# A change to a kernel

A Trainium2 kernel in raw Bass. Each change is traced through the code before it is run; then its result is given, and at the end why.

## The inputs

From the reference program:

~~~python
D_MODEL = 1024
BATCH = 1
SEQ = 128
DEPTH = 2
DEC_BATCH = 1
DEC_SEQ = 256
PAST_LEN = 128
GRID_W = 64
BRANCH_W = 512
N_BRANCH = 4
H_A = 4
DH_A = 128
MLSTM_CHUNK = 128
H_B = 8
DH_B = 64
NA_ROWS = 8
NA_COLS = 16
NA_QCB = 16
NA_KSPAN = 32
H_C = 8
KV_C = 2
DH_C = 64
SWA_WINDOW = 128
SWA_BLK = 128
H_D = 4
DH_D = 64
QBLK = 128
N_GROUPS = 4
EXP_PER_GROUP = 4
N_EXPERTS = N_GROUPS * EXP_PER_GROUP
TOP_K_INNER = 2
D_EXPERT = 256
ROPE_BASE = 10000.0
EPS = 1e-6
IN_SPLITS = (H_A * DH_A, H_A * DH_A, H_A * DH_A, H_A * DH_A, 2 * H_A, 2 * H_A,
             H_B * DH_B, H_B * DH_B, H_B * DH_B,
             H_C * DH_C, KV_C * DH_C, KV_C * DH_C,
             H_D * 2 * DH_D, H_D * 2 * DH_D, H_D * 2 * DH_D,
             N_BRANCH * D_MODEL)
N_IN = sum(IN_SPLITS)
kernel_name = 'hybrid_diffusion_trunk_step'
F32 = jnp.float32
~~~

The reference program's inputs, by name, type and shape:

~~~text
x_prompt: float32 [1, 128, 1024]
x_sample: float32 [1, 256, 1024]
cache_nat_k: float32 [1, 2, 128, 8, 64]
cache_nat_v: float32 [1, 2, 128, 8, 64]
cache_swa_k: float32 [1, 2, 128, 2, 64]
cache_swa_v: float32 [1, 2, 128, 2, 64]
cache_diff_k: float32 [1, 2, 128, 4, 128]
cache_diff_v: float32 [1, 2, 128, 4, 128]
state_mlstm_C: float32 [1, 2, 2, 4, 128, 128]
state_mlstm_n: float32 [1, 2, 2, 4, 128]
state_mlstm_m: float32 [1, 2, 2, 4]
c: float32 [1, 1024]
c_ctx: float32 [1024]
norm_mix: float32 [2, 1024]
norm_ffn: float32 [2, 1024]
norm_final: float32 [1024]
w_mod: float32 [2, 1024, 6144]
b_mod: float32 [2, 6144]
w_in: float32 [2, 1024, 10000]
mlstm_i_bias: float32 [2, 2, 4]
mlstm_f_bias: float32 [2, 2, 4]
mlstm_norm: float32 [2, 512]
nat_rpb: float32 [2, 8, 15, 31]
swa_sink: float32 [2, 8]
diff_lq1: float32 [2, 64]
diff_lk1: float32 [2, 64]
diff_lq2: float32 [2, 64]
diff_lk2: float32 [2, 64]
diff_subln: float32 [2, 128]
w_branch: float32 [2, 4, 512, 1024]
w_out: float32 [2, 1024, 1024]
router_group: float32 [2, 1024, 4]
router_expert: float32 [2, 1024, 16]
w_exp_gate: float32 [2, 16, 1024, 256]
w_exp_up: float32 [2, 16, 1024, 256]
w_exp_down: float32 [2, 16, 256, 1024]
~~~

## The kernel

This version passes the check below. Parts that the changes do not touch are left out, as marked.

~~~python
from contextlib import ExitStack
import numpy as np
import concourse.bass as bass
from concourse import mybir
F32 = mybir.dt.float32
F32R = mybir.dt.float32r
ALU = mybir.AluOpType
ACT = mybir.ActivationFunctionType
AX = mybir.AxisListType.X
P = 128
D = 1024
DEPTH = 2
T_LAT, T_CTX, PAST = 256, 128, 128
TILES = (T_LAT + T_CTX) // P
# ... lines 15 to 20 left out
KD = D // P
EPS = 1e-6
NEG = -1e30
CHUNKS = [("proj", s, 512, 4) for s in ("Aq", "Ak", "Av", "Ao", "Cq")]
# ... lines 25 to 30 left out
CHUNK_NO = {c[1] if c[0] == "proj" else c[:2]: i for i, c in enumerate(CHUNKS)}
GEMM = []
for _c, (_kind, _arg, _w, _nu) in enumerate(CHUNKS):
    GEMM += [(_c, _i, _nu) for _i in range(_nu)]
NG = len(GEMM)
FIRST_UNIT = {}
# ... lines 37 to 39 left out
LAST_UNIT = {c: FIRST_UNIT[c] + CHUNKS[c][3] - 1 for c in FIRST_UNIT}
GRP = 4
NT = GRP + (TILES * P - GRP) // P
OVER = NT - GRP
UNITS = [(_e, _u) for _e in (0, 1) for _u in range(4)] + [(0, 4), (0, 5)]
# ... lines 45 to 50 left out
UT = len(UNITS)
NMOD = 6 * KD
MQ = 4
# ... lines 54 to 57 left out
AU = [(ty, t, j) for ty in "BCD" for t in range(TILES) for j in range(4)]
ROPE = [("C", "q", 0), ("C", "q", 1), ("C", "k", 0), ("C", "k", 2), ("C", "k", 1),
        ("D", "q", 0), ("D", "q", 1), ("D", "k", 0), ("D", "k", 1)]
# ... lines 61 to 66 stand in the diff
        after[g] += steps
    put(0, ("dma", "stateC"))
# ... lines 69 to 100 left out
    for at, r in zip(ROPE_AFTER, ROPE):
# ... lines 102 to 125 left out
    for c in range(4):
        put(FIRST_UNIT[CHUNK_NO["branch", (3, 1)]], ("mt", c))
# ... lines 128 to 136 stand in the diff
    branch3 = steps.index(("gemm", FIRST_UNIT[CHUNK_NO["branch", (3, 0)]]))
    assert d_done < NG
# ... lines 139 to 145 stand in the diff
assert set(TP_NO) == set(TP)
STREAM = [s for s in SCHEDULE if s[0] in ("mod", "gemm")]
NU = len(STREAM) + GRP * UT
RAW = 6
# ... lines 150 to 158 stand in the diff
_o = 0
# ... lines 160 to 163 left out
class Signal:
    def __init__(self, handle, name, per_layer, unit=1, credit=0):
        self.handle, self.name, self.per_layer, self.unit, self.credit, self.n = handle, name, per_layer, unit, credit, 0
    def of(self, instruction):
        instruction.then_inc(self.handle, self.unit)
        self.n += 1
    def at(self, layer, index):
        return self.handle, self.value(layer, index)
    def in_tile(self, layer, tile, per_tile, index):
        return self.handle, (layer * NT + tile) * per_tile + (index + 1 + self.credit)
    def value(self, layer, index):
        return (layer * self.per_layer + (index + 1 + self.credit)) * self.unit
def program(nc, a, out, counts):
    ctx = ExitStack()
    with ctx:
        def sb(name, shape, dt=F32):
            return ctx.enter_context(nc.sbuf_tensor(name, shape, dt))
        signals = {}
        def sg(name, unit=1, credit=0):
            h = ctx.enter_context(nc.semaphore(name))
            signals[name] = Signal(h, name, counts.get(name, 1000), unit, credit)
            return signals[name]
        raw = sb("raw", [P, RAW, 1024])
# ... lines 187 to 190 left out
        bhi0_at = (nc.sbuf_base + 31) // 32 * 32
# ... lines 192 to 200 left out
        qT = sb("qT", [P, 4, TILES * P])
        kT_at = (nc.sbuf_base + 31) // 32 * 32
        kT = sb("kT", [P, 4, TILES * P + PAST])
        ehi = nc.alloc_sbuf_tensor_at("ehi", [P, 2, TILES * P], F32R, offset=kT_at)
# ... lines 205 to 210 stand in the diff
        vc = sb("vc", [P, 512])
# ... lines 212 to 220 left out
        pcol = sb("pcol", [P, PCOLS])
        prow = sb("prow", [P, PROWS])
# ... lines 223 to 228 stand in the diff
        tri = sb("tri", [P, 2, P])
# ... lines 230 to 257 left out
        mrow = kdup[:, 0].rearrange("p a b n -> p (a b n)")
# ... lines 259 to 267 left out
        gact = sig[:, :, :].rearrange("p t n -> p (t n)")[:, TILES * DEXP:].rearrange("p (t n) -> p t n", t=TILES)
# ... lines 269 to 274 stand in the diff
        G = ctx.enter_context(nc.psum_tensor("G", [P, 3, 512], F32))
        S = ctx.enter_context(nc.psum_tensor("S", [P, 2, 512], F32))
        T = ctx.enter_context(nc.psum_tensor("T", [P, 2, 512], F32))
        O = ctx.enter_context(nc.psum_tensor("O", [P, 512], F32))
        w_in = [sg(f"w_in{i}", 16) for i in range(RAW)]
        w_more = [sg(f"w_more{i}", 16) for i in range(RING - RAW)]
# ... lines 281 to 284 left out
        ev_act = sg("ev_act")
# ... lines 286 to 291 stand in the diff
        hf_dve, hh_act, hl_dve = sg("hf_dve"), sg("hh_act"), sg("hl_dve")
# ... lines 293 to 299 stand in the diff
        mc_act, ct_dve, m_out = sg("mc_act"), sg("ct_dve"), sg("m_out", 16)
        ct_in = sg("ct_in", 16)
# ... lines 302 to 308 stand in the diff
        to_pe, th_act, tl_dve = sg("to_pe"), sg("th_act"), sg("tl_dve")
        lam_dve, lam_act = sg("lam_dve"), sg("lam_act")
        gt_pe, gr_act, g_out, g_in = sg("gt_pe"), sg("gr_act"), sg("g_out", 16), sg("g_in", 16)
        mt_pe, mh_act, ml_dve = sg("mt_pe"), sg("mh_act"), sg("ml_dve")
# ... lines 313 to 324 left out
        layer_end = sg("layer_end", credit=1)
# ... lines 326 to 338 left out
        def unit_done(g):
            c, i, n = GEMM[g]
            if i == n - 1:
                return tile_pe, TILES * c + TILES - 1
            return unit_pe, g - c
        def evacuated(c, t):
            if CHUNKS[c][0] in ("proj", "gate"):
                return ev_act, TILES * sum(CHUNKS[i][0] in ("proj", "gate") for i in range(c)) + t
            return ev_dve, TILES * sum(CHUNKS[i][0] not in ("proj", "gate") for i in range(c)) + t
# ... lines 348 to 358 left out
        def load_bias(act, l, b):
# ... lines 360 to 363 left out
            else:
                for m in range(2):
# ... lines 366 to 372 stand in the diff
            gl, el = rt[:, :, 0:4], rt[:, :, 4:20]
# ... lines 374 to 386 left out
            two, size, tiles, base, first, diff, slot = (rw[:, 1, 60:64], rw[:, 0, 60:64], rw[:, 0, 64:68], rw[:, 0, 68:72],
# ... lines 388 to 393 left out
            for t in range(TILES):
# ... lines 395 to 400 stand in the diff
                       gsel[:, t].unsqueeze(2).to_broadcast([P, 4, 4]), ALU.mult))
# ... lines 402 to 414 left out
            own(tt(sel2, sel2, b4(rw[:, :, 4:5]), ALU.mult))
# ... lines 416 to 421 stand in the diff
            own(V.tensor_scalar(tiles, tiles, 128.0, None, ALU.mult))
# ... lines 423 to 445 left out
        def _(sp):
            rows = a["tokens"]
            for dst, src in ((ident[:, :], a["ident"]), (tri[:, :, :], a["tri"]), (cmask[:, :, :], a["cmask"]),
# ... lines 449 to 454 stand in the diff
                gs = [None if s[0] == "mod" else s[1] for s in STREAM]
                def released(p):
# ... lines 457 to 463 stand in the diff
                    w_in[p % RAW].of(sp.dma_start(raw[:, p % RAW, :], a["units"][bass.ds(l * NU + p, 1), :, :]
# ... lines 465 to 467 left out
                for p in range(RAW):
                    released(p - RAW)
# ... lines 470 to 487 stand in the diff
                    elif s == ("experts",):
                        def expert_load(n, block):
                            r = n % RING
                            w = w_more[r] if r < RAW else w_in[r - RAW]
                            w.of(sp.dma_start(
                                expert_raw(n), a["units"][bass.ds(block + (l * NU + len(STREAM) + n % RAW), 1), :, :]
# ... lines 494 to 510 stand in the diff
                        def next_block(i, k, block):
                            for n in range(k * RAW, (k + 1) * RAW):
                                sp.wait_ge(*e_lo.in_tile(l, i, UT, n))
# ... lines 514 to 529 left out
            sp.wait_ge(layer_end.handle, DEPTH + 1)
            sp.dma_start(yacc[:, 0, :], a["norm_final"].partition_broadcast(P)).then_inc(fin_gain_in, 16)
            for t in range(TILES):
                sp.wait_ge(fin_y_dve, t + 1)
                sp.dma_start(out["tokens"][t], xn[:, t, :]).then_inc(fin_out, 16)
            sp.wait_ge(fin_out, 16 * TILES)
            for s, n in ((kv_out["B"], 2), (kv_out["C"], 2), (kv_out["D"], 2), (m_out, 6), (x_saved, 1), (g_out, 2)):
                sp.wait_ge(s.handle, 16 * n * DEPTH)
        @block.gpsimd
        def _(pool):
# ... lines 540 to 544 left out
            pool.memset(dummy[:, 0:1], 0.0).then_inc(lo_done.handle, RAW)
            pool.memset(dummy[:, 9:10], 0.0).then_inc(e_unit.handle, RAW)
            pool.memset(dummy[:, 10:11], 0.0).then_inc(e_lo.handle, RAW)
# ... lines 548 to 554 stand in the diff
                chain = [0]
                def need(s, i):
                    pool.wait_ge(s.handle, s.value(l, i))
                def own(ins):
                    pool_ord.of(ins)
                    chain[0] += 1
                    pool.wait_ge(*pool_ord.at(l, chain[0] - 1))
                def carry(c=0):
                    nc.gpsimd.tensor_tensor(dummy[:, c:c + 1], ones[:, 0:1], ones[:, 0:1], ALU.mult)
                def split(g):
                    pool.wait_ge(*hi_done.at(l, g))
                    k = g % CONV
                    lo_done.of(nc.gpsimd.tensor_tensor(wlo[:, k, :], raw[:, POS_OF[g] % RAW, :], whi[:, k, :].bitcast(F32),
                                                       ALU.subtract))
# ... lines 569 to 571 left out
                    return nc.gpsimd.tensor_tensor(dst, dst, cval[:, 0, 0:width], ALU.pow)
# ... lines 573 to 586 stand in the diff
# ... lines 587 to 643 left out
                    elif s == ("experts",):
# ... lines 645 to 647 left out
                        def rows_out(i):
# ... lines 649 to 651 left out
                            pool.wait_ge(y_out.handle, y_out.value(l, 0) + i * 16)
                            yo_free.of(nc.gpsimd.tensor_tensor(dummy[:, 12:13], ones[:, 0:1], ones[:, 0:1], ALU.mult))
                        def rows_in(i):
# ... lines 655 to 660 stand in the diff
# ... lines 661 to 676 left out
            nc.gpsimd.tensor_scalar(st[:, 0:3], st[:, 0:3], 1.0 / D, EPS, ALU.mult, ALU.add).then_inc(fin_rstd_pool, 1)
# ... lines 678 to 680 left out
        def _(act):
# ... lines 682 to 687 stand in the diff
                    act.wait_ge(s.handle, s.value(l, i))
                def own(ins):
                    act_ord.of(ins)
                    chain[0] += 1
                    act.wait_ge(*act_ord.at(l, chain[0] - 1))
                def split(g):
                    p = POS_OF[g]
                    w = w_in[p % RAW]
                    act.wait_ge(w.handle, w.value(l, p // RAW))
                    if g >= CONV:
                        need(*unit_done(g - CONV))
# ... lines 699 to 705 stand in the diff
                def rows_high(hf, i):
                    act.wait_ge(*q_t.in_tile(l, i, 2, hf))
# ... lines 708 to 714 left out
                def small_out(i, w):
                    act.wait_ge(*sp_pe.at(l, i))
                    sp_act.of(nc.scalar.activation(prob[0:w, 0, 0, :], O[0:w, 0:384], ACT.Copy))
                for s in SCHEDULE:
# ... lines 719 to 724 stand in the diff
                        for t in range(TILES):
                            if w == 1:
# ... lines 727 to 735 stand in the diff
                                                            .rearrange("p (t n) -> p t n", t=TILES), ACT.Copy))
# ... lines 737 to 745 left out
                    elif s[0] == "gemm":
# ... lines 747 to 751 left out
                        if i == n - 1 and kind in ("proj", "gate"):
                            for t in range(TILES):
# ... lines 754 to 764 left out
                                else:
# ... lines 766 to 768 left out
                                    if t == 0 and arg == "Bq":
                                        act.wait_ge(*rope_dve.at(l, 4))
# ... lines 771 to 811 left out
                    elif s == ("prepare",):
                        act.wait_ge(*par_in.at(l, 2))
                        smh_act.of(nc.scalar.activation(smhi[:, :, :], small[:, :, :], ACT.Copy))
                        act.wait_ge(*lam_dve.at(l, 0))
# ... lines 816 to 824 stand in the diff
# ... lines 825 to 829 left out
                    elif s[0] == "tp":
                        ty, w, j = s[1:]
                        i = TP_NO[ty, w, j]
                        act.wait_ge(*tp_pe.at(l, i))
# ... lines 834 to 890 left out
                    elif s[0] == "pv":
# ... lines 892 to 896 left out
                        else:
                            n = TYPES.index(ty)
                            if u == 12:
                                need(kv_out["B"], 1)
                                act.wait_ge(*rope_dve.at(l, 8))
# ... lines 902 to 904 left out
                    elif s == ("hn", 0):
                        act.wait_ge(*mh_dve.at(l, MU.index((1, 2))))
# ... lines 907 to 921 left out
                    elif s[0] == "mt":
                        c = s[1]
                        act.wait_ge(*mt_pe.at(l, c))
# ... lines 925 to 933 stand in the diff
                        rows_high(1, 0)
                    elif s == ("experts",):
                        def one_tile(i, last):
                            def tanh(e):
                                act.wait_ge(*e_unit.in_tile(l, i, UT, GATED[e]))
# ... lines 939 to 955 left out
                            act.wait_ge(*e_unit.in_tile(l, i, UT, UT - 1))
# ... lines 957 to 962 left out
            act.wait_ge(layer_end.handle, DEPTH + 1)
# ... lines 964 to 967 left out
        def _(pe):
            pe.wait_ge(const_in, 16 * NCONST)
# ... lines 970 to 975 stand in the diff
                    if i > passed.get(s.name, -1):
                        passed[s.name] = i
                        pe.wait_ge(s.handle, s.value(l, i))
                read = {b: None for b in ("S0", "S1", "T0", "T1", "O")}
                def free(*banks):
                    last = {}
                    for b in banks:
                        if read[b] is not None:
                            sgl, i = read[b]
                            last[sgl.name] = (sgl, max(i, last.get(sgl.name, (sgl, i))[1]))
                    for sgl, i in last.values():
                        need(sgl, i)
                def three(dst, st_hi, st_lo, mv_hi, mv_lo, start, stop):
# ... lines 989 to 998 stand in the diff
                        if j % MQ == 0:
                            free("O")
# ... lines 1001 to 1003 left out
                        for k in range(KD):
                            for q in range(MQ):
                                mm = nc.tensor.matmul(O[32 * q:32 * q + 32, c0:c0 + P], cond[:, k, :],
                                                      raw[:, MODPOS[j - MQ + 1 + q] % RAW, k * P:(k + 1) * P],
                                                      start=(k == 0), stop=(k == KD - 1))
# ... lines 1009 to 1022 stand in the diff
                            need(hf_dve, KD + c)
                            free(f"S{c % 2}")
                            for t in range(TILES):
                                mm = nc.tensor.transpose(S[:, c % 2, t * P:(t + 1) * P],
# ... lines 1027 to 1032 stand in the diff
                            free(f"T{c % 2}")
# ... lines 1034 to 1038 left out
                            if w and c:
# ... lines 1040 to 1045 stand in the diff
                        kind, arg, width, _ = CHUNKS[c]
# ... lines 1047 to 1071 left out
                    elif s == ("mgate",) or s == ("route",):
# ... lines 1073 to 1085 left out
                        if w == 16:
                            mg_pe.of(mm)
# ... lines 1088 to 1098 stand in the diff
                        for t in range(TILES):
# ... lines 1100 to 1251 left out
                    elif s[0] == "to":
# ... lines 1253 to 1255 left out
                        for t in range(TILES):
                            mm = nc.tensor.transpose(T[:, j % 2, t * P:(t + 1) * P],
                                                     slot["AD"[i] + "q"][:, t, j * P:(j + 1) * P], ident[:, :])
# ... lines 1259 to 1265 stand in the diff
                        read["T1"] = (gr_act, s[1])
# ... lines 1267 to 1276 left out
                    elif s == ("experts",):
                        def gate_up(i, e, u):
                            n = UNITS.index((e, u))
                            pe.wait_ge(*e_lo.in_tile(l, i, UT, n))
# ... lines 1281 to 1286 left out
                        def down(i, e, f):
                            n = UNITS.index((e, 4 + f))
                            pe.wait_ge(*e_lo.in_tile(l, i, UT, n))
# ... lines 1290 to 1303 left out
                        def turn(i):
                            pe.wait_ge(hs_in.handle, hs_in.value(l, 0) + (i - 1) * 16)
# ... lines 1306 to 1310 left out
                        def one_tile(i, last):
                            pe.wait_ge(*q_lo.in_tile(l, i, 2, 1))
                            for n, (e, u) in enumerate(UNITS):
# ... lines 1314 to 1323 left out
                                if n in TURN_HID:
# ... lines 1325 to 1331 stand in the diff
                        for hf in range(2):
                            for c in range(4):
                                for t in range(TILES):
                                    mm = nc.tensor.matmul((T[:, 1, :], G[:, 2, :])[hf][:, c * P:(c + 1) * P],
# ... lines 1336 to 1341 stand in the diff
                                                  start=(t == 0), stop=(t == TILES - 1))
# ... lines 1343 to 1347 left out
        def _(dve):
# ... lines 1349 to 1353 left out
            nc.vector.tensor_scalar(cond[:, :, :], cond_t, 0.5, None, ALU.mult).then_inc(cond_dve, 1)
            nc.vector.memset(dummy[:, 2:3], 0.0).then_inc(layer_end.handle, 1)
            nc.vector.memset(dummy[:, 4:5], 0.0).then_inc(e_hid.handle, 2)
# ... lines 1357 to 1362 stand in the diff
                    dve.wait_ge(s.handle, s.value(l, i))
                def own(*instructions):
                    for ins in instructions:
                        dve_ord.of(ins)
                        chain[0] += 1
                    dve.wait_ge(*dve_ord.at(l, chain[0] - 1))
                V = nc.vector
                def tt(o, i0, i1, op):
                    return V.tensor_tensor(o, i0, i1, op)
                def heads(ap):
# ... lines 1373 to 1378 stand in the diff
                def rows_low(hf, i):
                    dve.wait_ge(*q_hi.in_tile(l, i, 2, hf))
                    c4 = slice(4 * hf, 4 * hf + 4)
                    q_lo.of(tt(hlo[:, c4, 0:P], (T[:, 1, :], G[:, 2, :])[hf].rearrange("p (c n) -> p c n", c=4),
                               hhi[:, c4, 0:P].bitcast(F32), ALU.subtract))
                for s in SCHEDULE:
                    if s == ("prepare",):
# ... lines 1386 to 1392 left out
                        own(tt(lam[:, 5:6], lam[:, 4:5], row("lam", 0, 1), ALU.subtract))
# ... lines 1394 to 1413 stand in the diff
                        def low(c):
# ... lines 1415 to 1431 left out
                    elif s[0] == "gemm":
# ... lines 1433 to 1446 left out
                        if i == n - 1 and kind == "wout":
                            dve.wait_ge(*g_in.at(l, 1))
                            for t in range(TILES):
                                dve.wait_ge(*tile_pe.at(l, TILES * c + t))
                                if arg == 0:
                                    dve.wait_ge(*x_in.at(l, 0))
                                    dve.wait_ge(*ev_pool.at(l, pooled(CHUNK_NO["branch", (3, 1)], t)))
# ... lines 1454 to 1651 left out
# ... lines 1652 to 1658 stand in the diff
# ... lines 1659 to 1727 left out
def _stream(i):
    units = np.empty((DEPTH, NU, P, 1024), np.float32)
    o = {}
    at = 0
# ... lines 1732 to 1769 left out
def _layout(i):
# ... lines 1771 to 1774 left out
    pcol = np.concatenate([cols(i["norm_mix"]), cols(i["norm_ffn"]), cols(i["b_mod"]),
# ... lines 1776 to 1797 left out
    cond = np.zeros((P, KD, 32), np.float32)
# ... lines 1799 to 1831 left out
~~~

## The check

Each version is built for the chip and then run in the instruction-level simulator with its race detector on. The run must end, and the outputs must be finite and agree with the reference within bounds. A version can fail by a data race, a semaphore race, a deadlock, NaN or inf, wrong values, a read of memory that it has not written, or a refusal by the build. The simulator fills memory that was never written with NaN and refuses most reads of bytes that still belong to an earlier tile. The race detector takes semaphore waits and drains, with what follows from them, as order. Queue order serves between TensorE's matmuls and transposes, except in the row-tile case below; on another engine it does not order a compute instruction's write after an earlier compute instruction's read, whatever the distance. It also counts as data races, when nothing orders them, two engines on one PSUM bank and 32-partition quadrant, reads included; two matmuls from different row tiles of one tiling mode into one bank and quadrant; and two Pool instructions in which different Q7 cores both read or both write the same 16 partitions, the cores being counted from each operand's start partition. A wait on an engine's compute instruction covers its earlier compute instructions. Most reads of SBUF or PSUM bytes last written under another tensor's name are refused, padding included.

## Change 1, to the kernel above

~~~diff
--- before.py
+++ after.py
@@ -61,6 +61,8 @@
 ROPE_AFTER = (20, 21, 22, 22, 23, 43, 45, 47, 49)
 BIASED = [u for u, (ty, t, j) in enumerate(AU) if ty in "BC" and t < 2]
 SMALL = 36
+NEXT = 2 * KD
+assert DEPTH == 2
 def schedule():
     after = {g: [] for g in range(-1, NG)}
     def put(g, *steps):
@@ -128,9 +130,7 @@
     for c in range(4, 8):
         put(FIRST_UNIT[CHUNK_NO["wout", 0]] + 1, ("mt", c))
     put(max(d_done, LAST_UNIT[CHUNK_NO["gate", (3, 0)]]), ("dma", "loadX"))
-    steps = [("mod", j) for j in range(4)] + [("dma", "params")] + [("mod", j) for j in range(4, 8)]
-    steps += [("modv", 0), ("modt", 0)]
-    steps += [("mod", j) for j in range(8, 16)] + [("modv", 1), ("modt", 1), ("dma", "saveX"), ("norm", 0), ("prepare",)]
+    steps = [("dma", "params"), ("dma", "saveX"), ("norm", 0), ("prepare",)]
     for g in range(NG):
         steps.append(("gemm", g))
         steps += after[g]
@@ -139,7 +139,7 @@
     late = [s for s in steps[branch3:] if s in [("to", 1, i) for i in range(4)] or s in (("hn", 1), ("hr", 1)) or
             (s[0] in ("sc", "sn", "pt", "pv") and s[1] >= 24)]
     steps = steps[:branch3] + late + [s for s in steps[branch3:] if s not in late]
-    steps += [("norm", 1), ("route",), ("experts",), ("end",)]
+    steps += [("norm", 1)] + [("mod", j) for j in range(NEXT)] + [("route",), ("experts",), ("end",)]
     return steps
 SCHEDULE = schedule()
 TP_NO = {s[1:]: i for i, s in enumerate(s for s in SCHEDULE if s[0] == "tp")}
@@ -150,9 +150,11 @@
 RING = 2 * RAW
 CONV = 3
 NBLOCK = OVER * UT // RAW
-assert UT % RING == 0 and len(STREAM) % RAW == 0 and NG % CONV == 0 and UT % CONV == 0
+assert UT % RING == 0 and NG % CONV == 0 and UT % CONV == 0
 POS_OF = [p for p, s in enumerate(STREAM) if s[0] == "gemm"]
-MODPOS = [p for p, s in enumerate(STREAM) if s[0] == "mod"]
+MODPOS = {s[1]: p for p, s in enumerate(STREAM) if s[0] == "mod"}
+RINGN = len(STREAM) - NEXT
+assert all(MODPOS[j] == RINGN + j for j in range(NEXT))
 PC_NMIX, PC_NFFN, PC_BMOD, PC_N = 0, KD, 2 * KD, 2 * KD + NMOD
 PCOLS = PC_N + 2 * H_A
 ROWS = {}
@@ -205,6 +207,7 @@
         elo = nc.alloc_sbuf_tensor_at("elo", [P, 2, TILES * P], F32R, offset=kT_at + 4 * 2 * TILES * P)
         hn = nc.alloc_sbuf_tensor_at("hn", [P, TILES, ROW], F32, offset=bhi0_at)
         hs = nc.alloc_sbuf_tensor_at("hs", [P, ROW], F32, offset=bhi0_at + 4 * (TILES + 1) * D)
+        spare = nc.alloc_sbuf_tensor_at("spare", [P, 2, D], F32, offset=bhi0_at + 4 * (TILES + 1) * D)
         yo = nc.alloc_sbuf_tensor_at("yo", [P, D], F32, offset=pB_at)
         h_sorted = nc.dram_tensor("h_sorted", (NT * P, ROW), F32, kind="Internal").ap()
         y_sorted = nc.dram_tensor("y_sorted", (NT * P, D), F32, kind="Internal").ap()
@@ -223,6 +226,7 @@
         cT = sb("cT", [P, 2 * H_A, DH_A])
         modc = sb("modc", [P, 6, KD, 2])
         acol = sb("acol", [P, KD, 2])
+        modn = sb("modn", [P, NEXT, 2])
         cond = sb("cond", [P, KD, 32])
         grow = sb("grow", [16, P])
         ident = sb("ident", [P, P])
@@ -269,6 +273,11 @@
         more = [yacc[:, t, :] for t in range(TILES)]
         more += [pB[:, :, :, :].rearrange("p a t n -> p (a t n)")[:, (1 + i) * D:(2 + i) * D] for i in range(TILES)]
         assert len(more) == RING - RAW
+        kTf, qTf = kT[:, :, :].rearrange("p j n -> p (j n)"), qT[:, :, :].rearrange("p j n -> p (j n)")
+        home = [kTf[:, 0:D], kTf[:, D:2 * D], qTf[:, 0:D], spare[:, 0, :], spare[:, 1, :]]
+        home += [raw[:, r, :] for r in (2, 3, 4, 5, 0, 1)]
+        home += home[0:5]
+        assert len(home) == NEXT
         def row(name, lo=0, hi=None):
             s, e = ROWS[name]
             return prow[:, s + lo:(s + hi if hi is not None else e)]
@@ -286,6 +295,9 @@
         ev_dve = sg("ev_dve")
         ev_pool = sg("ev_pool")
         mod_pe, mod_act, modt_pe, mod_dve = sg("mod_pe"), sg("mod_act"), sg("modt_pe"), sg("mod_dve")
+        nx_in = [sg(f"nx_in{q}", 16, credit=MQ) for q in range(NEXT // MQ)]
+        nx_pe, nx_act, nxt_pe, nx_dve = (sg("nx_pe", credit=NEXT), sg("nx_act", credit=2), sg("nxt_pe", credit=2),
+                                         sg("nx_dve", credit=2))
         par_in, x_saved, x_in = sg("par_in", 16), sg("x_saved", 16), sg("x_in", 16)
         sq_act, rstd_pool, xn_dve, nt_pe = sg("sq_act"), sg("rstd_pool"), sg("xn_dve"), sg("nt_pe")
         xn_act, hl_pool = sg("xn_act"), sg("hl_pool")
@@ -293,7 +305,7 @@
         smh_act, sml_dve = sg("smh_act"), sg("sml_dve")
         mg_pe, mg_dve, ln_act, lf_dve = sg("mg_pe"), sg("mg_dve"), sg("ln_act"), sg("lf_dve")
         mb_pe, cc_dve = sg("mb_pe"), sg("cc_dve")
-        tp_pe, tp_act, rope_dve = sg("tp_pe"), sg("tp_act"), sg("rope_dve")
+        tp_pe, tp_act, rope_dve = sg("tp_pe"), sg("tp_act", 2), sg("rope_dve")
         diag_pool, m1_pe, mmax_dve, mexp_act, ms_dve = (sg("diag_pool"), sg("m1_pe"), sg("mmax_dve"), sg("mexp_act"),
                                                         sg("ms_dve"))
         kw_pool, m2_pe, sT_act, m3_pe, mh_dve = sg("kw_pool"), sg("m2_pe"), sg("sT_act"), sg("m3_pe"), sg("mh_dve")
@@ -302,7 +314,7 @@
         bz_pool = sg("bz_pool")
         keys_in, vals_in, bias_in = sg("keys_in", 16), sg("vals_in", 16), sg("bias_in", 16)
         kv_out = {ty: sg(f"kv_out{ty}", 16) for ty in "BCD"}
-        sc_pe, sa_dve, nm_dve, ex_act, pn_dve = sg("sc_pe"), sg("sa_dve"), sg("nm_dve"), sg("ex_act"), sg("pn_dve")
+        sc_pe, sa_dve, nm_dve, ex_act, pn_dve = sg("sc_pe"), sg("sa_dve", 3), sg("nm_dve"), sg("ex_act"), sg("pn_dve")
         pt_pe, pa_act, pb_dve, pv_pe = sg("pt_pe"), sg("pa_act"), sg("pb_dve"), sg("pv_pe")
         oh_act, ol_dve, yd_act = sg("oh_act"), sg("ol_dve"), sg("yd_act")
         hs_dve, hr_pool, tanh_act, hn_dve = sg("hs_dve"), sg("hr_pool"), sg("tanh_act"), sg("hn_dve")
@@ -366,7 +378,7 @@
                     bias_in.of(act.dma_start(bias[:, m, 0:T_LAT], a["swa_mask"][t]))
         def bias_index(b):
             return b if b < 8 else (9 if b < 12 else 11)
-        def route(dve, need, own, tt, rows_low):
+        def route(dve, need, own, tt, rows_low, next_mods):
             V = nc.vector
             need(rt_pe, 0)
             own(V.tensor_copy(rt[:, :, :], O[:, 0:60].rearrange("p (t n) -> p t n", t=TILES)))
@@ -395,6 +407,7 @@
                 ins = V.tensor_scalar(sel[:, t, :], order[:, 4 + NT:4 + NT + P], cum[:, t, 0:1], gsel[:, t, 0:1],
                                       ALU.is_equal, ALU.mult)
             sel_dve.of(ins)
+            next_mods(0)
             prod = rw[:, :, 32:48].rearrange("p t (g e) -> p t g e", g=4)
             for t in range(TILES):
                 own(tt(prod[:, t], el[:, t].rearrange("p (g e) -> p g e", g=4),
@@ -416,6 +429,7 @@
             own(tt(sel1, sel1, sel2, ALU.add))
             gates_dve.of(tt(hn[:, :, D:ROW], sel1, b4(rw[:, :, 15:16]), ALU.mult))
             rows_low(1)
+            next_mods(1)
             at = order[:, 4:4 + GRP]
             own(V.tensor_scalar(tiles, size, 128.5, None, ALU.is_gt))
             own(V.scalar_tensor_tensor(tiles, size, 256.5, tiles, ALU.is_gt, ALU.add))
@@ -449,6 +463,14 @@
                              (rope_t[:, :, :], a["rope"]), (cond[:, :, :], a["cond"]),
                              (order[:, :], a["order"]), (x[:, 0, :], rows[0]), (x[:, 1, :], rows[1]), (x[:, 2, :], rows[2])):
                 sp.dma_start(dst, src).then_inc(const_in, 16)
+            def next_mod(j, layer):
+                return sp.dma_start(home[j], a["units"][bass.ds(layer * NU + (RINGN + j), 1), :, :]
+                                    .rearrange("a p n -> p (a n)"))
+            for j in range(NEXT):
+                if j in (11, 15):
+                    sp.wait_ge(nx_pe.handle, MQ if j == 11 else 2 * MQ)
+                next_mod(j, 0).then_inc(nx_in[j // MQ].handle, 16)
+            sp.wait_ge(nx_pe.handle, 3 * MQ)
             with sp.Fori(0, DEPTH) as l:
                 def need(s, i):
                     sp.wait_ge(s.handle, s.value(l, i))
@@ -457,7 +479,7 @@
                     if p < 0:
                         sp.wait_ge(*e_lo.in_tile(l, 0, UT, p))
                     elif gs[p] is None:
-                        sp.wait_ge(*mod_pe.at(l, STREAM[p][1]))
+                        sp.wait_ge(*mod_pe.at(l, STREAM[p][1] - NEXT))
                     else:
                         sp.wait_ge(*lo_done.at(l, gs[p]))
                 def load(p):
@@ -470,18 +492,18 @@
                     load(p)
                 p = 0
                 for s in SCHEDULE:
-                    if s[0] in ("mod", "gemm"):
-                        if p + RAW < len(STREAM):
+                    if s[0] in ("mod", "gemm") and p < RINGN:
+                        if p + RAW < RINGN:
                             released(p)
                             load(p + RAW)
                         p += 1
                     elif s == ("dma", "params"):
-                        sp.wait_ge(*layer_end.at(l, -1))
                         par_in.of(sp.dma_start(pcol[:, :], layer_of("pcol").rearrange("a p n -> p (a n)")))
                         par_in.of(sp.dma_start(prow[:, :], layer_of("prow").rearrange("a n -> (a n)").partition_broadcast(P)))
                         par_in.of(sp.dma_start(small[:, :, :], layer_of("small").rearrange("a p k n -> p (a k) n")))
                         sp.wait_ge(const_in, 16 * NCONST)
                     elif s == ("dma", "saveX"):
+                        sp.wait_ge(*layer_end.at(l, -1))
                         x_saved.of(sp.dma_start(a["x_scratch"].rearrange("t p n -> p t n"), x))
                     elif s == ("dma", "stateC"):
                         ct_in.of(sp.dma_start(cT[:, :, :], layer_of("state_C").rearrange("a p h n -> p (a h) n")))
@@ -494,17 +516,32 @@
                                 .rearrange("a p n -> p (a n)")))
                         def block_at(b):
                             return sp.value_load(gidx[0:1, b:b + 1], min_val=0, max_val=GRP * UT - RAW)
+                        def next_layer(j):
+                            nx_in[j // MQ].of(next_mod(j, DEPTH - 1 - l))
+                        need(sc_pe, len(AU) - 1)
+                        for j in range(3):
+                            next_layer(j)
+                        need(*unit_done(LAST_UNIT[CHUNK_NO["branch", (3, 1)]]))
+                        for j in range(3, 5):
+                            next_layer(j)
+                        need(mt_pe, 3)
                         need(kv_out["D"], 1)
-                        sp.wait_ge(*tp_pe.at(l, TP_NO["D", "k", 3]))
-                        sp.wait_ge(*mt_pe.at(l, 3))
                         for n in range(TILES):
                             expert_load(n, 0)
-                        for r in range(RAW):
-                            released(len(STREAM) - RAW + r)
-                            expert_load(RAW + r, RAW)
+                        for j in range(5, 11):
+                            released(max(p for p in range(RINGN) if p % RAW == (2, 3, 4, 5, 0, 1)[j - 5]))
+                            next_layer(j)
+                        need(nx_pe, MQ - 1)
+                        for j in range(11, 15):
+                            next_layer(j)
                         need(nt_pe, 2 * KD - 1)
                         for n in range(TILES, RAW):
                             expert_load(n, 0)
+                        need(nx_pe, 2 * MQ - 1)
+                        next_layer(15)
+                        need(nx_pe, 3 * MQ - 1)
+                        for r in range(RAW):
+                            expert_load(RAW + r, RAW)
                         need(*evacuated(CHUNK_NO["wout", 1], TILES - 1))
                         sp.wait_ge(*g_out.at(l, 1))
                         load_gate(sp, 1)
@@ -548,7 +585,7 @@
             pool.memset(dummy[:, 11:12], 0.0).then_inc(yo_free.handle, 1)
             pool.memset(zeros, 0.0).then_inc(zero_pool, 1)
             pool.wait_ge(zero_pool, 1)
-            pool.wait_ge(mod_pe.handle, 12)
+            pool.wait_ge(nx_pe.handle, NEXT)
             for i in range(NT):
                 pool.dma_start(h_sorted[i * P:(i + 1) * P, :], zeros).then_inc(zero_out, 16)
             with pool.Fori(0, DEPTH) as l:
@@ -573,14 +610,14 @@
                 first = True
                 for s in SCHEDULE:
                     if s[0] == "norm":
+                        if s[1] == 0:
+                            split(0)
+                            split(1)
                         pool.wait_ge(*sq_act.at(l, 3 * s[1] + 2))
                         if first:
                             pool.wait_ge(start_dve, 6)
                             first = False
                         rstd_pool.of(rstd(st[:, 0:3], st[:, 0:3], D, 3, None))
-                        if s[1] == 0:
-                            split(0)
-                            split(1)
                         for c in range(1, KD, 2):
                             pool.wait_ge(*hf_dve.at(l, KD * s[1] + c))
                             pool.wait_ge(*hh_act.at(l, KD * s[1] + c))
@@ -655,6 +692,7 @@
                             carry(13)
                             hs_in.of(nc.gpsimd.dma_start(hs[:, :], h_sorted[bass.ds(i * P, P), :]))
                         pool.wait_ge(*h_out.at(l, TILES - 1))
+                        pool.wait_ge(*nx_pe.at(l, NEXT - 1))
                         rows_in(1)
                         with pool.Fori(0, NT - 2) as i:
                             pool.wait_ge(*e_hid.in_tile(l, i, GRP, GRP - 1))
@@ -682,6 +720,11 @@
             act.wait_ge(const_in, 16 * NCONST)
             nc.scalar.activation(cond_t, cond[:, :, :], ACT.Tanh, scale=0.5).then_inc(cond_act, 1)
             nc.scalar.activation(dummy[:, 1:2], ident[:, 0:1], ACT.Copy).then_inc(hi_done.handle, RAW)
+            for h in range(2):
+                act.wait_ge(nx_pe.handle, (h + 1) * KD)
+                if h:
+                    act.wait_ge(nxt_pe.handle, h)
+                nc.scalar.activation(mrow, G[:, h, 0:2 * P], ACT.Copy).then_inc(nx_act.handle, 1)
             with act.Fori(0, DEPTH) as l:
                 chain = [0]
                 def need(s, i):
@@ -699,7 +742,7 @@
                     hi_done.of(nc.scalar.activation(whi[:, g % CONV, :], raw[:, p % RAW, :], ACT.Copy))
                 def high(i, n):
                     r = n % RING
-                    w, first = (w_more[r], 0) if r < RAW else (w_in[r - RAW], len(STREAM) // RAW)
+                    w, first = (w_more[r], 0) if r < RAW else (w_in[r - RAW], len(range(r - RAW, RINGN, RAW)))
                     act.wait_ge(w.handle, w.value(l, first + n // RING) + i * (16 * (UT // RING)))
                     act.wait_ge(*e_unit.in_tile(l, i, UT, n - CONV))
                     hi_done.of(nc.scalar.activation(whi[:, n % CONV, :], expert_raw(n), ACT.Copy))
@@ -719,6 +762,8 @@
                     if s[0] == "norm":
                         w = s[1]
                         if w == 0:
+                            split(0)
+                            split(1)
                             act.wait_ge(layer_end.handle, layer_end.value(l, -1))
                         else:
                             need(kv_out["B"], 1)
@@ -727,9 +772,6 @@
                                 act.wait_ge(*ev_pool.at(l, pooled(CHUNK_NO["wout", 1], t)))
                             sq_act.of(nc.scalar.activation(xn[:, t, :], x[:, t, :], ACT.Square,
                                                            accum_out=st[:, t:t + 1]))
-                        if w == 0:
-                            split(0)
-                            split(1)
                         def back(c):
                             act.wait_ge(*nb_pe.at(l, c))
                             nb_act.of(nc.scalar.activation(hn[:, :, c * P:(c + 1) * P], S[:, c % 2, 0:384]
@@ -816,9 +858,9 @@
                         lam_act.of(nc.scalar.activation(lam[:, 2:4], lam[:, 0:2], ACT.Exp))
                     elif s[0] == "modv":
                         g = s[1]
-                        act.wait_ge(*mod_pe.at(l, KD * g + KD - 1))
-                        if g:
-                            act.wait_ge(*modt_pe.at(l, g - 1))
+                        act.wait_ge(*mod_pe.at(l, KD * g + KD - 1 - NEXT))
+                        if g > 2:
+                            act.wait_ge(*modt_pe.at(l, g - 3))
                         if g == 2:
                             act.wait_ge(*tp_pe.at(l, TP_NO["C", "k", 1]))
                         mod_act.of(nc.scalar.activation(mrow, O[:, 256:512], ACT.Copy))
@@ -925,9 +967,16 @@
                         mh_act.of(nc.scalar.activation(hhi[:, c, :], T[:, c % 2, 0:384], ACT.Copy, scale=0.5))
                     elif s == ("route",):
                         need(*unit_done(NG - 1))
+                        def next_rows(h):
+                            act.wait_ge(*nx_pe.at(l, KD * h + KD - 1))
+                            if h:
+                                act.wait_ge(*nxt_pe.at(l, 0))
+                            nx_act.of(nc.scalar.activation(mrow, G[:, h, 0:2 * P], ACT.Copy))
                         for n in range(3):
                             high(0, n)
+                        next_rows(0)
                         small_out(1, 20)
+                        next_rows(1)
                         rows_high(0, 0)
                         act.wait_ge(*rt_dve.at(l, 0))
                         rt_act.of(nc.scalar.activation(rw[:, :, 0:5], rw[:, :, 8:13], ACT.Exp))
@@ -970,6 +1019,25 @@
             nc.tensor.transpose(T[:, 0, 0:P], ident[:, :], ident[:, :]).then_inc(unit_pe.handle, CONV)
             pe.wait_ge(start_dve, 1)
             pe.wait_ge(cond_dve, 2)
+            def next_quad(q, signal):
+                for k in range(KD):
+                    for i in range(MQ):
+                        mm = nc.tensor.matmul(G[32 * i:32 * i + 32, q // 2, P * (q % 2):P * (q % 2 + 1)], cond[:, k, :],
+                                              home[MQ * q + i][:, k * P:(k + 1) * P], start=(k == 0), stop=(k == KD - 1))
+                        if k == KD - 1:
+                            signal(mm)
+            def next_turned(h):
+                for b in range(2):
+                    mm = nc.tensor.transpose(T[:, 0, (2 * h + b) * P:(2 * h + b + 1) * P], mrow[:, b * P:(b + 1) * P],
+                                             ident[:, :])
+                return mm
+            for q in range(NEXT // MQ):
+                pe.wait_ge(nx_in[q].handle, 16 * MQ)
+                next_quad(q, lambda mm: mm.then_inc(nx_pe.handle, 1))
+                if q % 2:
+                    pe.wait_ge(nx_act.handle, q // 2 + 1)
+                    next_turned(q // 2).then_inc(nxt_pe.handle, 1)
+            pe.wait_ge(nx_dve.handle, 2)
             with pe.Fori(0, DEPTH) as l:
                 passed = {}
                 def need(s, i):
@@ -989,10 +1057,18 @@
                     nc.tensor.matmul(dst, st_hi, mv_hi, start=start, stop=False)
                     nc.tensor.matmul(dst, st_hi, mv_lo, start=False, stop=False)
                     return nc.tensor.matmul(dst, st_lo, mv_hi, start=False, stop=stop)
+                def quad(q):
+                    need(nx_in[q], MQ - 1)
+                    next_quad(q, nx_pe.of)
+                def turned(h):
+                    need(nx_act, h)
+                    nxt_pe.of(next_turned(h))
                 pe.wait_ge(*yo_act.in_tile(l, 0, 1, -1))
                 for s in SCHEDULE:
                     if s[0] == "mod":
                         j = s[1]
+                        if j < NEXT:
+                            continue
                         p = MODPOS[j]
                         w = w_in[p % RAW]
                         pe.wait_ge(w.handle, w.value(l, p // RAW))
@@ -1009,14 +1085,14 @@
                                 if k == KD - 1:
                                     mod_pe.of(mm)
                     elif s[0] == "modv":
-                        read["O"] = (mod_act, s[1])
+                        read["O"] = (mod_act, s[1] - 2)
                     elif s[0] == "modt":
-                        need(mod_act, s[1])
+                        need(mod_act, s[1] - 2)
                         free("T1")
                         for b in range(2):
                             mm = nc.tensor.transpose(T[:, 1, b * P:(b + 1) * P], mrow[:, b * P:(b + 1) * P], ident[:, :])
                         modt_pe.of(mm)
-                        read["T1"] = (mod_dve, s[1])
+                        read["T1"] = (mod_dve, s[1] - 2)
                     elif s[0] == "norm":
                         w = s[1]
                         def back(c):
@@ -1027,6 +1103,9 @@
                                                          probT[:, c % 2, 0, t * P:(t + 1) * P], ident[:, :])
                             nb_pe.of(mm)
                             read[f"S{c % 2}"] = (nb_act, c)
+                        if w:
+                            need(*evacuated(CHUNK_NO["wout", 1], 0))
+                            quad(0)
                         need(xn_dve, 2 * w + 1)
                         need(xn_act, w)
                         for c in range(KD):
@@ -1040,6 +1119,7 @@
                                 back(c - 1)
                         if w:
                             back(KD - 1)
+                            quad(1)
                     elif s[0] == "gemm":
                         g = s[1]
                         c, i, n = GEMM[g]
@@ -1088,11 +1168,16 @@
                             read["O"] = (mg_dve, 0)
                         else:
                             rt_pe.of(mm)
+                            need(*evacuated(CHUNK_NO["wout", 1], 1))
+                            quad(2)
                             need(rg_dve, 0)
                             for o, m in ((128, tri[:, 0, :]), (140, ones[:, :])):
                                 mm = nc.tensor.matmul(O[:, o:o + 12].rearrange("p (t n) -> p t n", t=TILES), m,
                                                       rw[:, :, 16:20], start=True, stop=True)
                             rc_pe.of(mm)
+                            free("T0")
+                            turned(0)
+                            quad(3)
                     elif s == ("mcum",):
                         need(lf_dve, 0)
                         free("O")
@@ -1259,7 +1344,7 @@
                         to_pe.of(mm)
                         read[f"T{j % 2}"] = (tl_dve, 4 * i + j)
                     elif s[0] == "gt":
-                        need(mod_dve, 2 if s[1] == 0 else 5)
+                        need(mod_dve, 3 * s[1])
                         free("T1")
                         gt_pe.of(nc.tensor.transpose(T[0:16, 1, 0:P], modc[:, 2 + 3 * s[1], :, :]
                                                      .rearrange("p j c -> p (j c)"), ident[:, :]))
@@ -1325,7 +1410,7 @@
                                     turn_hid(i, TURN_HID.index(n))
                                 if n == TURN_NEXT and not last:
                                     turn(i + 1)
-                        free("T0", "T1", "S0", "S1", "O")
+                        free("T1", "S0", "S1", "O")
                         need(*evacuated(CHUNK_NO["wout", 1], 2))
                         need(nb_act, KD - 1)
                         need(sel_dve, 0)
@@ -1336,6 +1421,7 @@
                                                           hn[:, t, (4 * hf + c) * P:(4 * hf + c + 1) * P], sel[:, t, :],
                                                           start=(t == 0), stop=(t == TILES - 1))
                             q_t.of(mm)
+                        turned(1)
                         need(gates_dve, 0)
                         for t in range(TILES):
                             mm = nc.tensor.matmul(O[:, 0:GRP], sel[:, t, :], hn[:, t, D:ROW],
@@ -1357,6 +1443,12 @@
             nc.vector.memset(dummy[:, 5:6], 0.0).then_inc(e_hl.handle, 1)
             nc.vector.memset(dummy[:, 6:7], 0.0).then_inc(yo_act.handle, 1)
             dve.wait_ge(start_dve, 8)
+            def next_cols(h):
+                return nc.vector.tensor_copy(modn[:, KD * h:KD * h + KD, :],
+                                             T[:, 0, 2 * P * h:2 * P * (h + 1)].rearrange("p (j c) -> p j c", c=32)[:, :, 0:2])
+            for h in range(2):
+                dve.wait_ge(nxt_pe.handle, h + 1)
+                next_cols(h).then_inc(nx_dve.handle, 1)
             with dve.Fori(0, DEPTH) as l:
                 chain = [0]
                 def need(s, i):
@@ -1373,6 +1465,12 @@
                     return ap.rearrange("p (h n) -> p h n", h=4)
                 def wide(col4):
                     return col4.unsqueeze(2).to_broadcast([P, 4, P])
+                def gains(g, o):
+                    own(V.tensor_scalar(acol[:, :, :], modc[:, g, :, :], 1.0, None, ALU.add))
+                    own(tt(acol[:, :, :], acol[:, :, :], pcol[:, o:o + KD].unsqueeze(2).to_broadcast([P, KD, 2]), ALU.mult))
+                def next_mods(h):
+                    need(nxt_pe, h)
+                    nx_dve.of(next_cols(h))
                 def unit_low(i, n):
                     dve.wait_ge(hi_done.handle, hi_done.value(l, NG + n) + i * UT)
                     e_lo.of(tt(wlo[:, n % CONV, :], expert_raw(n), whi[:, n % CONV, :].bitcast(F32), ALU.subtract))
@@ -1394,20 +1492,21 @@
                         own(V.tensor_copy(mst[:, 0:8], row("m0")))
                     elif s[0] == "modt":
                         g = s[1]
-                        if g == 0:
-                            dve.wait_ge(*par_in.at(l, 2))
-                        dve.wait_ge(*modt_pe.at(l, g))
+                        dve.wait_ge(*modt_pe.at(l, g - 2))
                         b = pcol[:, PC_BMOD + KD * g:PC_BMOD + KD * (g + 1)]
                         mod_dve.of(tt(modc[:, g, :, :], T[:, 1, 0:256].rearrange("p (j c) -> p j c", c=32)[:, :, 0:2],
                                       b.unsqueeze(2).to_broadcast([P, KD, 2]), ALU.add))
-                        if g in (1, 4):
-                            dve.wait_ge(*mod_dve.at(l, g))
-                            o = PC_NMIX if g == 1 else PC_NFFN
-                            own(V.tensor_scalar(acol[:, :, :], modc[:, g, :, :], 1.0, None, ALU.add))
-                            own(tt(acol[:, :, :], acol[:, :, :],
-                                   pcol[:, o:o + KD].unsqueeze(2).to_broadcast([P, KD, 2]), ALU.mult))
+                        if g == 4:
+                            dve.wait_ge(*mod_dve.at(l, g - 2))
+                            gains(g, PC_NFFN)
                     elif s[0] == "norm":
                         w = s[1]
+                        if w == 0:
+                            dve.wait_ge(*par_in.at(l, 2))
+                            dve.wait_ge(*nx_dve.at(l, -1))
+                            own(tt(modc[:, 0:2, :, :].rearrange("p g j c -> p (g j) c"), modn[:, :, :],
+                                   pcol[:, PC_BMOD:PC_BMOD + NEXT].unsqueeze(2).to_broadcast([P, NEXT, 2]), ALU.add))
+                            gains(1, PC_NMIX)
                         dve.wait_ge(*rstd_pool.at(l, w))
                         for t in (0, 2):
                             xn_dve.of(V.tensor_scalar(xn[:, t, :], x[:, t, :], st[:, t:t + 1], None, ALU.mult))
@@ -1652,7 +1751,7 @@
                     elif s == ("route",):
                         for n in range(3):
                             unit_low(0, n)
-                        route(dve, need, own, tt, lambda hf: rows_low(hf, 0))
+                        route(dve, need, own, tt, lambda hf: rows_low(hf, 0), next_mods)
                     elif s == ("experts",):
                         def one_tile(i, last):
                             def hidden(e):
~~~

### Trace

1. Hunks in order.
 - `NEXT = 16`. The sixteen `("mod", j)` steps move from the head of the schedule to after `("norm", 1)`. `MODPOS` becomes a dict, and `RINGN = len(STREAM) - 16`.
 - New `spare` tensor at the address of `hs`, new `modn`, and `home` slots in kT, qT, spare and raw.
 - New semaphores `nx_in[0..3]`, `nx_pe`, `nx_act`, `nxt_pe`, `nx_dve` with credits. `tp_act` gets unit 2 and `sa_dve` unit 3.
 - `route` gains `next_mods` calls.
 - SP: prologue loads, the ring stops at RINGN, the `layer_end` wait moves from params to saveX, and next-layer loads join experts.
 - Pool: the zero-fill wait becomes `nx_pe` 16, the splits move before norm 0, and there is one new wait before `rows_in(1)`.
 - ACT: prologue row copies from G to `mrow`, splits moved, `high` counts changed, `next_rows` added.
 - PE: `next_quad` writes banks G0/G1 and `next_turned` writes bank T0, in the prologue and in the loop. "T0" leaves one `free` call.
 - DVE: `next_cols` reads T0 in the prologue and in route. The norm-0 shift and gain come from `modn`.

2. Are the prologue loads ordered with their reads? j=0..10 go to distinct homes. j=11 reuses home 0 after `nx_pe` 4, when quad 0 (j 0..3) is done; j=12, 13, 14 reuse homes 1, 2, 3, also quad 0. j=15 reuses home 4, read by quad 1, after `nx_pe` 8. `sp.wait_ge(nx_pe.handle, 3 * MQ)` precedes the ring loads into raw; raw homes are j=5..10, last read in quad 2, which ends at 12. Each `nx_in[q]` gets four increments of 16 and PE waits for 64. This closes.

3. Do the credits match? `nx_pe`: the prologue adds 16, and layer 0 index 15 gives 0+15+1+16 = 32. `nx_in`: `value(0,3)` = (4+4)*16 = 128, which is 64 from the prologue plus 64 from the layer. `nx_act`, `nxt_pe` and `nx_dve` have credit 2. `nx_dve.at(l, -1)` is 2 for layer 0 and 4 for layer 1. Mod indices j-16 and modv/modt indices g-2 start at 0. The unit changes pass through `value`, which multiplies the whole count. No mismatch appears on printed lines.

4. Do the moved splits overwrite whi slots still in use? `split(0)` of layer 1 has no unit_done wait, since g < CONV. ACT's previous tile contains `act.wait_ge(*e_unit.in_tile(l, i, UT, UT - 1))`, so the last expert unit's matmuls are complete. Pool's split waits for the matching `hi_done`, which inherits that. Closed.

5. Is the params load safe without `layer_end`? SP has already waited for `e_lo` of the expert blocks, and the ring's `released(p - RAW)` again waits for the last expert conversions. Printed users of pcol and small precede those on their engines. The remaining users are in left-out lines. No failure follows here.

6. G and mrow in the prologue. Quads 0 and 1 fill G0 columns 0:128 and 128:256, with four column positions at partitions 0, 32, 64, 96. ACT copies G0 after `nx_pe` 8. Quads 2 and 3 use G1, copied after 16. ACT's second write to mrow waits for `nxt_pe` 1, after the first transposes. The two ACT reads and PE's current bank are kept apart.

7. T0 in the prologue, by hand.
 - q=1: PE waits `nx_act` 1. `next_turned(0)` transposes into `T[:, 0, 0:256]` and raises `nxt_pe` to 1.
 - DVE: `dve.wait_ge(nxt_pe.handle, 1)`, then `next_cols(0)` reads `T[:, 0, 0:256]` on all partitions and raises `nx_dve` to 1.
 - q=2: PE waits only `nx_in[2]`, then writes G1.
 - q=3: PE waits `nx_in[3]` and `nx_act` 2, then `next_turned(1)` writes `T[:, 0, 256:512]`.

8. Can PE write T0 while DVE reads it? The columns are disjoint, but 512 fp32 make one 2 KiB bank, so both touch bank T0 in all four quadrants. The Trainium skill's PSUM page counts accesses by bank and quadrant, disjoint columns included, and says the hardware does not arbitrate.

9. Does any chain place `next_cols(0)` before `next_turned(1)`? `nx_act` 2 comes from ACT, which waited `nx_pe` 16 and `nxt_pe` 1, both PE signals. `nx_in[3]` comes from SP, whose waits are on `nx_pe` 4 and 8. Neither ACT nor SP waits on `nx_dve`. The only prologue wait on it, `pe.wait_ge(nx_dve.handle, 2)`, stands after the q loop. Nothing orders the pair. The long gap filled by loads and 64 matmuls makes overlap in time unlikely, but it is not a semaphore order.

10. Does the loop repeat it? DVE issues `sel_dve.of(ins)` and then `next_mods(0)`, the read of T0. PE waits `sel_dve` 0, which covers work before that increment and not the read after it. PE then issues the `q_t` matmuls into T1 and G2 and `turned(1)` into T0. `need(gates_dve, 0)`, which would cover the read, comes after `turned(1)`. `turned(1)` itself needs only `nx_act` 1, whose chain holds `nx_pe`, `nxt_pe` and work up to `small_out(1, 20)`. The same pair is open again, in a tighter window.

11. Remaining places. `spare` is written by DMA and read under its own name through `home`; Pool waits `nx_pe` NEXT-1 before `rows_in(1)` refills that space as `hs`. `modn` is written in full by two halves before norm 0 reads it after `nx_dve`. The `(DEPTH - 1 - l) * NU` index reaches layer 1 and then layer 0, both in bounds. `high` counts w_in uses by `len(range(r - RAW, RINGN, RAW))`, correct for an uneven ring. The zeros buffer and its aliases are left out.

12. Weighing: loads, credits, splits and shapes close on printed lines. The bank-T0 pair, the DVE read of the first half against PE's transposes into the second half, lacks order in the prologue before any layer runs, and again in route/experts. It depends on bank granularity rather than byte overlap, which the check includes. The forecast is a data race on PSUM bank T0, met first in the prologue. The residual doubt is whether the detector flags a pair far apart in simulated time.

Verdict before the run: it fails with a data race (chance of passing: 23 in 100).

### Result

The version failed with a data race.

~~~text
PsumBankConflict: PSUM bank conflict (core 0): PE WRITE(T) and the earlier DVE READ(T) both use PSUM bank 5, partitions 0-31, and nothing orders them: the earlier instruction is DVE instruction #7 and engine PE is only synchronized with DVE instructions through #2.
Prior Instruction I-11036 : DVE TensorCopy wait:S[nxt_pe]>=1 out=[dt.float32@modn_set:[[32, 128], [1, 16]]] in=[dt.float32@T_set:[[1024, 128], [32, 8], [1, 2]]]  update:S[nx_dve]++1
Current Instruction I-5982 :  PE Matmult wait:S[nx_act]>=2 out=[dt.float32@T_set+256:[[1024, 128], [1, 128]]] in=[dt.float32@ident_set:[[128, 128], [1, 128]], dt.float32@kdup_set:[[768, 128], [1, 128]]] start_tensor_calc=True stop_tensor_calc=True is_transpose=True tile_size=(128, 128) tile_position=(0, 0) 
~~~

## Trying a fix

Steps 9 and 10 found it: bank 5 is T0, DVE #7 the read `next_cols(0)`, the PE write `next_turned(1)` behind only `nx_act` 2. `next_mods(1)` is likely exposed too, if left-out expert matmuls write T0. PE must wait on `nx_dve` at all three places.

~~~diff
--- before.py
+++ after.py
@@ -1037,4 +1037,6 @@
                 if q % 2:
                     pe.wait_ge(nx_act.handle, q // 2 + 1)
+                    if q // 2:
+                        pe.wait_ge(nx_dve.handle, q // 2)
                     next_turned(q // 2).then_inc(nxt_pe.handle, 1)
             pe.wait_ge(nx_dve.handle, 2)
@@ -1063,4 +1065,6 @@
                 def turned(h):
                     need(nx_act, h)
+                    if h:
+                        need(nx_dve, h - 1)
                     nxt_pe.of(next_turned(h))
                 pe.wait_ge(*yo_act.in_tile(l, 0, 1, -1))
@@ -1424,4 +1428,5 @@
                         turned(1)
                         need(gates_dve, 0)
+                        need(nx_dve, 1)
                         for t in range(TILES):
                             mm = nc.tensor.matmul(O[:, 0:GRP], sel[:, t, :], hn[:, t, D:ROW],
~~~

Each T0 read now precedes PE's next write: counts 1 in the prologue, 3 and 4 in layer 0, with credit 2. No cycle appears: `next_mods(0)` needs only `turned(0)`, and `next_mods(1)` needs `turned(1)`, issued before the new wait, plus `rows_high(1, 0)`. The residual risk is a second fault in the change's aliases, hidden by this early stop; it weighs less than the closed orders. Chance of passing: 73 in 100.

The patched version passed the check.

The run confirms that the prologue race is gone and no other fault shows; the patched version was not run on a chip. The first two waits cure the fault at both printed writes of the second half. The third rests on a guess at left-out expert lines and may be more order than needed: it holds PE's `O[:, 0:GRP]` matmuls behind `next_mods(1)`. No hunk was tested alone.

## Why change 1 failed

The deciding rule is from the check text and the Trainium skill's PSUM page: two engines conflict per bank and 32-partition quadrant, even at disjoint columns. Before the change, `modt` set `read["T1"]` to `mod_dve`, so a later `free("T1")` made PE wait for DVE's read; `next_turned` has no such record.

On a chip the same page gives wrong reads and status 1004 when such accesses meet in time. The missing order is a real hazard, but whether these two would overlap was not run.

The trace in hindsight. The verdict before the run was right. Steps 7 to 9 decided it. Step 12's doubt, whether the detector would flag a pair far apart, is settled as far as the run goes: it does flag this pair, and its message names the missing order; the distance in time is not printed.

Step 10's loop fault was not reported, since the prologue stopped first, but the printed lines support it: `next_mods(0)` follows `sel_dve.of(ins)`, and `need(gates_dve, 0)` follows `turned(1)`. The patched version orders that pair through `need(nx_dve, h - 1)`. Recounted, the values hold: 128 for `nx_in`, 32 for `nx_pe`, 2 and 4 for `nx_dve.at(l, -1)`, 64 matmuls in quads 2 and 3. Steps 5 and 11 leave users and aliases in left-out lines; the patched version's pass shows no fault there in the simulator.

To carry over. When a result is split into halves that share one PSUM bank and 32-partition quadrant, and another engine reads the first half before the second is written, look for a wait, or a chain of waits, that puts the write after that read; disjoint columns do not replace it.
